# Phase 1 head norms: sums of squares for q, k and the HGRN2 output moved from one fp32 matmul to a split float32r pair

A Trainium2 kernel in raw Bass, reviewed for correctness before it was run.

## The reference

~~~python
import jax, jax.numpy as jnp
from jax import lax
import numpy as np
D_MODEL = 2048
BATCH = 1
SEQ = 512
DEPTH = 1
SB_HEADS = 8
SB_HEAD_DIM = 128
SB_WIDTH = SB_HEADS * SB_HEAD_DIM
SB_BLOCK = 128
HG_HEADS = 8
HG_KEY_DIM = 128
HG_VAL_DIM = 128
HG_K_WIDTH = HG_HEADS * HG_KEY_DIM
HG_V_WIDTH = HG_HEADS * HG_VAL_DIM
HG_CHUNK = 64
IN_COLS = 3 * SB_WIDTH + 2 * HG_K_WIDTH + 2 * HG_V_WIDTH + 2 * D_MODEL
D_FF = 5632
CONV_WIDTH = 3
EPS = 1e-6
kernel_name = "hybrid_stickbreaking_hgrn2_convffn"
def rmsnorm(x, g):
    xf = x.astype(jnp.float32)
    y = xf * lax.rsqrt(jnp.mean(xf * xf, axis=-1, keepdims=True) + EPS)
    return (y * g.astype(jnp.float32)).astype(x.dtype)
def split_heads(a, n_heads):
    b, s, w = a.shape
    return a.reshape(b, s, n_heads, w // n_heads).transpose(0, 2, 1, 3)
def merge_heads(a):
    b, h, s, d = a.shape
    return a.transpose(0, 2, 1, 3).reshape(b, s, h * d)
def stick_breaking_attention(q, k, v):
    seq = q.shape[2]
    scale = SB_HEAD_DIM ** -0.5
    outs = []
    for blk in range(seq // SB_BLOCK):
        t0, t1 = blk * SB_BLOCK, (blk + 1) * SB_BLOCK
        qb = q[:, :, t0:t1].astype(jnp.float32)
        kb = k[:, :, :t1].astype(jnp.float32)
        z = jnp.einsum('bhtd,bhsd->bhts', qb, kb) * scale
        t_idx = t0 + jnp.arange(SB_BLOCK)[:, None]
        s_idx = jnp.arange(t1)[None, :]
        strict = s_idx < t_idx
        log_keep = jnp.where(strict, jax.nn.log_sigmoid(-z), 0.0)
        later = lax.cumsum(log_keep, axis=3, reverse=True) - log_keep
        log_w = jnp.where(strict, jax.nn.log_sigmoid(z) + later, -jnp.inf)
        w = jnp.exp(log_w)
        outs.append(jnp.einsum('bhts,bhsd->bhtd', w, v[:, :, :t1].astype(jnp.float32)))
    return jnp.concatenate(outs, axis=2).astype(v.dtype)
def hgrn2_chunkwise(q, k, v, log_f):
    b_, h_, seq, dk = q.shape
    dv = v.shape[-1]
    n_chunks = seq // HG_CHUNK
    def to_chunks(a):
        return jnp.moveaxis(a.astype(jnp.float32).reshape(b_, h_, n_chunks, HG_CHUNK, a.shape[-1]), 2, 0)
    qc, kc, vc, gc = to_chunks(q), to_chunks(k), to_chunks(v), to_chunks(log_f)
    causal = jnp.tril(jnp.ones((HG_CHUNK, HG_CHUNK), dtype=bool))[:, :, None]
    def step(state, inp):
        qi, ki, vi, gi = inp
        b = jnp.cumsum(gi, axis=2)
        o_inter = jnp.einsum('bhtd,bhde->bhte', qi * jnp.exp(b), state)
        diff = b[:, :, :, None, :] - b[:, :, None, :, :]
        decay = jnp.exp(jnp.where(causal, diff, -jnp.inf))
        scores = jnp.einsum('bhtd,bhsd,bhtsd->bhts', qi, ki, decay)
        o_intra = jnp.einsum('bhts,bhse->bhte', scores, vi)
        b_last = b[:, :, -1:, :]
        k_dec = ki * jnp.exp(b_last - b)
        new_state = jnp.exp(b_last[:, :, 0, :])[..., None] * state + jnp.einsum('bhsd,bhse->bhde', k_dec, vi)
        return new_state, o_inter + o_intra
    state0 = jnp.zeros((b_, h_, dk, dv), jnp.float32)
    _, o = lax.scan(step, state0, (qc, kc, vc, gc))
    return jnp.moveaxis(o, 0, 2).reshape(b_, h_, seq, dv)
def causal_depthwise_conv(a, w, bias):
    seq = a.shape[1]
    a_pad = jnp.pad(a, ((0, 0), (CONV_WIDTH - 1, 0), (0, 0)))
    out = bias
    for j in range(CONV_WIDTH):
        out = out + w[j] * a_pad[:, j:j + seq]
    return out
def setup_inputs(seed: int = 0) -> dict:
    key = jax.random.key(seed)
    ks = jax.random.split(key, 16)
    f32 = jnp.float32
    nrm = lambda k, shape, s: jax.random.normal(k, shape, f32) * s
    return {
        "x": nrm(ks[0], (BATCH, SEQ, D_MODEL), 1.0),
        "g_mix": 1.0 + nrm(ks[1], (DEPTH, D_MODEL), 0.02),
        "w_in": nrm(ks[2], (DEPTH, D_MODEL, IN_COLS), D_MODEL ** -0.5),
        "g_q": 1.0 + nrm(ks[3], (DEPTH, SB_HEAD_DIM), 0.02),
        "g_k": 1.0 + nrm(ks[4], (DEPTH, SB_HEAD_DIM), 0.02),
        "lb_logits": nrm(ks[5], (DEPTH + 1, HG_K_WIDTH), 0.5),
        "g_hg_out": 1.0 + nrm(ks[6], (DEPTH, HG_VAL_DIM), 0.02),
        "p_a": nrm(ks[7], (DEPTH, SB_WIDTH, D_MODEL), SB_WIDTH ** -0.5),
        "p_b": nrm(ks[8], (DEPTH, HG_V_WIDTH, D_MODEL), HG_V_WIDTH ** -0.5),
        "w_o": nrm(ks[9], (DEPTH, D_MODEL, D_MODEL), D_MODEL ** -0.5),
        "g_ffn": 1.0 + nrm(ks[10], (DEPTH, D_MODEL), 0.02),
        "w_up": nrm(ks[11], (DEPTH, D_MODEL, 2 * D_FF), D_MODEL ** -0.5),
        "conv_w": nrm(ks[12], (DEPTH, CONV_WIDTH, 2 * D_FF), CONV_WIDTH ** -0.5),
        "conv_b": nrm(ks[13], (DEPTH, 2 * D_FF), 0.02),
        "w_down": nrm(ks[14], (DEPTH, D_FF, D_MODEL), D_FF ** -0.5),
    }
def reference(x, g_mix, w_in, g_q, g_k, lb_logits, g_hg_out, p_a, p_b, w_o,
              g_ffn, w_up, conv_w, conv_b, w_down):
    splits = [SB_WIDTH, 2 * SB_WIDTH, 3 * SB_WIDTH,
              3 * SB_WIDTH + HG_K_WIDTH, 3 * SB_WIDTH + 2 * HG_K_WIDTH,
              3 * SB_WIDTH + 2 * HG_K_WIDTH + HG_V_WIDTH,
              3 * SB_WIDTH + 2 * HG_K_WIDTH + 2 * HG_V_WIDTH,
              3 * SB_WIDTH + 2 * HG_K_WIDTH + 2 * HG_V_WIDTH + D_MODEL]
    lower_bounds = jnp.cumsum(jax.nn.softmax(lb_logits.astype(jnp.float32), axis=0), axis=0)
    h = x
    for layer in range(DEPTH):
        u = rmsnorm(h, g_mix[layer])
        proj = u @ w_in[layer]
        sb_q, sb_k, sb_v, hg_q, hg_f, hg_i, hg_og, gate_a, gate_b = jnp.split(proj, splits, axis=-1)
        q = rmsnorm(split_heads(sb_q, SB_HEADS), g_q[layer])
        k = rmsnorm(split_heads(sb_k, SB_HEADS), g_k[layer])
        v = split_heads(sb_v, SB_HEADS)
        y_a = merge_heads(stick_breaking_attention(q, k, v))
        lb = lower_bounds[layer].reshape(1, HG_HEADS, 1, HG_KEY_DIM)
        f = lb + (1.0 - lb) * jax.nn.sigmoid(split_heads(hg_f, HG_HEADS).astype(jnp.float32))
        o_b = hgrn2_chunkwise(jax.nn.silu(split_heads(hg_q, HG_HEADS)), 1.0 - f,
                              split_heads(hg_i, HG_HEADS), jnp.log(f))
        o_b = rmsnorm(o_b, g_hg_out[layer])
        y_b = (merge_heads(o_b) * jax.nn.silu(hg_og.astype(jnp.float32))).astype(h.dtype)
        m = jax.nn.sigmoid(gate_a) * (y_a @ p_a[layer]) + jax.nn.sigmoid(gate_b) * (y_b @ p_b[layer])
        h = h + m @ w_o[layer]
        up = rmsnorm(h, g_ffn[layer]) @ w_up[layer]
        up = causal_depthwise_conv(up, conv_w[layer], conv_b[layer])
        gate, val = jnp.split(up, 2, axis=-1)
        h = h + (jax.nn.silu(gate) * val) @ w_down[layer]
    return h
_drawn_inputs = setup_inputs
def setup_inputs(seed=0):
    import zlib
    import numpy as np
    out = dict(_drawn_inputs(seed))
    spreads = {}
    factors = {'g_mix': 4.102,
     'g_q': 28.393,
     'g_k': 26.674,
     'lb_logits': 2.908,
     'g_hg_out': 8.0,
     'g_ffn': 13.263,
     'conv_b': 13.085}
    for name, (base, spread) in spreads.items():
        noise = np.random.default_rng([zlib.crc32(name.encode()), seed]).standard_normal(out[name].shape)
        drawn = base * np.exp(spread * noise) if base else spread * noise
        out[name] = __import__('jax').numpy.asarray(drawn.astype(out[name].dtype))
    for name, factor in factors.items():
        out[name] = (out[name] * factor).astype(out[name].dtype)
    return out
~~~

## The kernel before

This version passed the check below.

Parts that the change does not touch are left out, as marked.

~~~python
import numpy as np
import concourse.bass as bass
from concourse import mybir
F32 = mybir.dt.float32
F32R = mybir.dt.float32r
I32 = mybir.dt.int32
ALU = mybir.AluOpType
ACT = mybir.ActivationFunctionType
P = 128
SEQ = 512
DM = 2048
KT = DM // P
HEADS = 8
FF = 5632
FT = FF // P
EPS = 1e-6
SCALE = float(P) ** -0.5
MASKED = -(2.0 ** 100)
UK = 8
UC = UK * P
WSLOTS = 4
LEAD = 3
NB = SEQ // P
LEVELS = 7
HEAD_UNITS = 22
HEAD_TILES = 11
HEADS_PER_BODY = 2
# ... lines 28 to 31 left out
GROUP = 4
GROUPS = FT // GROUP
UP_UNITS = 4 * GROUP
DOWN_UNITS = KT // 2
# ... lines 36 to 39 left out
GROUP_UNITS = UP_UNITS + DOWN_UNITS
UNITS = START4 + GROUPS * GROUP_UNITS
LAST_DOWN = UNITS - DOWN_UNITS
TILES2 = HEADS * HEAD_TILES
TILES3 = TILES2 + 2 * KT
TILES4 = TILES3 + KT
TILES_BODY4 = TILES4 + 2 * GROUP
GROUP_TILES = 2 * GROUP + KT
TILES_LAST = TILES_BODY4 + (GROUPS - 1) * GROUP_TILES
ROW = [0, 512, 896, 1152, 1280]
P_MIX, P_FFN, P_CONV = 0, KT, 2 * KT
P_LB0 = P_CONV + 2 * FT * 4
P_LB1 = P_LB0 + HEADS
P_GQ = P_LB1 + HEADS
P_GK, P_GH = P_GQ + 1, P_GQ + 2
NPAR = P_GQ + 3
DVE_STEPS1, ACT_STEPS1 = 110, 12
class Steps:
    def __init__(self, eng, sem):
        self.eng, self.sem, self.base, self.n = eng, sem, 0, 0
    def did(self, ins):
        ins.then_inc(self.sem, 1)
        self.n += 1
    def wait(self, back=0):
        self.eng.wait_ge(self.sem, self.base + (self.n - back))
def build_program(nc, x_t, wstream, params, out_t):
    gates_dram = nc.dram_tensor("gates_scratch", (KT, 2, P, SEQ), F32, kind="Internal").ap()
    h_dram = nc.dram_tensor("h_scratch", (P, KT * SEQ), F32, kind="Internal").ap()
    base = (nc.sbuf_base + 63) // 64 * 64
    T = SEQ * 4
    def sb(name, cols, at, dt=F32):
# ... lines 71 to 94 left out
    NZ = ROW[4]
# ... lines 96 to 98 left out
    sp_hi = sb("sp_hi", NZ, R3 + 8 * NZ, F32R)
    xl = sb("xl", LEVELS * SEQ, R3)
    at = R3 + 12 * NZ
    S = sb("S", NB * SEQ, at)
    cq = sb("cq", 6 * P, at + NB * T)
    kc = sb("kc", SEQ, at + NB * T + 4 * 6 * P)
    pre = sb("pre", SEQ, at + NB * T + 4 * 6 * P + T)
    suf = sb("suf", SEQ, at + NB * T + 4 * 6 * P + 2 * T)
    assert at + NB * T + 4 * 6 * P + 3 * T <= R4
    tile = [R4 + j * T for j in range(12)]
    qn, kn, v_in, v_tok = (sb(n, SEQ, tile[j]) for j, n in enumerate(("qn", "kn", "v_in", "v_tok")))
    sq, ms, rs, tmp, r_tok, og = (sb(n, SEQ, tile[4 + j]) for j, n in
                                  enumerate(("sq", "ms", "rs", "tmp", "r_tok", "og")))
    g_out = [sb(f"g_out{j}", SEQ, tile[10 + j]) for j in range(2)]
    g_in = [sb(f"g_in{j}", 2 * SEQ, tile[2 * j]) for j in range(2)]
    xr = [sb(f"xr{j}", SEQ, tile[j]) for j in range(2)]
    hb = [sb(f"hb{j}", SEQ, tile[10 + j]) for j in range(2)]
    PAD = 2
    a_pad = [sb("a_gate", SEQ + PAD, tile[0]), sb("a_val", SEQ + PAD, tile[0] + T + 32)]
    y_gate, y_val = sb("y_gate", SEQ, tile[3]), sb("y_val", SEQ, tile[4])
    c0 = R4 + 12 * T
    par = sb("par", NPAR, c0)
    c0 = (c0 + 4 * NPAR + 31) // 32 * 32
    lb = sb("lb", 4 * HEADS, c0)
    c0 += 16 * HEADS
    gq_s = sb("gq_s", 1, c0)
    wait_cell = sb("wait_cell", 1, c0 + 32)
    c0 += 64
    ident = sb("ident", P, c0)
    ones = sb("ones", P, c0 + 4 * P)
    ntri_r = sb("ntri_r", P, c0 + 8 * P, F32R)
    nones_r = sb("nones_r", P, c0 + 12 * P, F32R)
    ident_r = sb("ident_r", P, c0 + 16 * P, F32R)
    nmask_r = sb("nmask_r", P, c0 + 20 * P, F32R)
    lmask = sb("lmask", LEVELS * 64, c0 + 24 * P)
    assert base + c0 + 24 * P + 4 * LEVELS * 64 <= nc.sbuf_usable_end
    ntri, nones, nmask = (sb(n, P, tile[j]) for j, n in enumerate(("ntri", "nones", "nmask")))
    bank = [nc.alloc_psum_tensor(f"bank{j}", [P, SEQ], F32) for j in range(8)]
    Z = bank[2:6]
    misc_a, misc_b = bank[6], bank[7]
    BANKS2, BANKS3 = [2, 3, 4, 5], [6, 7, 0, 1]
    BANKS4 = [2, 3, 4, 5, 6, 7, 0, 1]
    sem = nc.alloc_semaphore
    w_in_slot = [sem(f"w_in_slot{j}") for j in range(WSLOTS)]
    w_hi_ready, w_ready = sem("w_hi_ready"), sem("w_ready")
    unit_done = sem("unit_done")
    tile_out = sem("tile_out")
    par_in = sem("par_in")
    x_arrived = [sem(f"x_arrived{j}") for j in range(8)]
    const_step, const_ready = sem("const_step"), sem("const_ready")
    u_hi_ready, u_ready, x_sq_ready = sem("u_hi_ready"), sem("u_ready"), sem("x_sq_ready")
    sumsq_ready, rms_sum, rms_ms, rms_rs, rms_step = (
        sem(n) for n in ("sumsq_ready", "rms_sum", "rms_ms", "rms_rs", "rms_step"))
    lb_exp, lb_max = sem("lb_exp"), sem("lb_max")
    sq_ready, ssq_done, ms_ready, rs_ready = sem("sq_ready"), sem("ssq_done"), sem("ms_ready"), sem("rs_ready")
    qk_ready, vt_done, vt_ready = sem("qk_ready"), sem("vt_done"), sem("vt_ready")
    z_done, log1p_ready, sp_ready = sem("z_done"), sem("log1p_ready"), sem("sp_ready")
    sp_hi_ready, sp_lo_ready, c_done, prob_ready = (
        sem("sp_hi_ready"), sem("sp_lo_ready"), sem("c_done"), sem("prob_ready"))
    mix_done, sig_ready, silu_done = sem("mix_done"), sem("sig_ready"), sem("silu_done")
    xl_ready, lev_done, sel_ready, cross_ready = (
        sem("xl_ready"), sem("lev_done"), sem("sel_ready"), sem("cross_ready"))
    yb_ready = sem("yb_ready")
    gate_stored = [sem(f"gate_stored{j}") for j in range(2)]
    y_hi_ready, y_ready = sem("y_hi_ready"), sem("y_ready")
    gate_in = [sem(f"gate_in{j}") for j in range(2)]
    gate_sig, m_raw_ready, m_hi_ready, m_ready = (
# ... lines 166 to 187 left out
    LEVEL_AT = {0: (0, 0), 1: (0, 256), 2: (1, 0), 3: (1, 256), 4: (0, 0), 5: (0, 256), 6: (1, 0)}
    ROUND = [(0, 1, 2, 3), (4, 5, 6)]
    with nc.Block() as block:
        @block.sync
        def _(sp_):
# ... lines 193 to 196 left out
            XC = KT * SEQ // 8
# ... lines 198 to 273 left out
        def _(act):
            steps = Steps(act, act_step)
            def split_hi(n, slot, arrived):
                act.wait_ge(w_in_slot[slot], arrived)
                act.wait_ge(unit_done, n + 1)
                act.activation(w_hi[:, slot * UC:(slot + 1) * UC], w_raw[:, slot * UC:(slot + 1) * UC],
                               ACT.Copy).then_inc(w_hi_ready, 1)
            def split_ahead(start, i, body, p):
                q = p + LEAD
# ... lines 283 to 291 left out
            XC = KT * SEQ // 4
            def squares(c):
                act.activation(x_sq[:, c * XC:(c + 1) * XC], x_in[:, c * XC:(c + 1) * XC],
                               ACT.Square).then_inc(x_sq_ready, 1)
            split_hi(0, 0, 16)
            for c in range(4):
                for k in range(4 * c, 4 * c + 4):
                    if k % 2 == 0:
                        act.wait_ge(x_arrived[k // 2], 16)
                    act.activation(cols(u_hi, k), cols(x_in, k), ACT.Copy,
                                   scale=col(par, P_MIX + k)).then_inc(u_hi_ready, 1)
                if c < LEAD - 1:
                    split_hi(c + 1, c + 1, 16)
                if c > 0:
                    squares(c - 1)
            squares(3)
            act.wait_ge(lb_max, 2)
            act.activation(lb[:, 0:2 * HEADS], lb[:, 2 * HEADS:4 * HEADS], ACT.Exp).then_inc(lb_exp, 1)
            def inv_sqrt_start(ready, value, done):
                act.wait_ge(ready, value)
                steps.did(act.activation(rs[:, :], ms[:, :], ACT.Ln))
                steps.wait()
                act.activation(rs[:, :], rs[:, :], ACT.Exp, scale=-0.5).then_inc(done, 1)
            def phase1_body(i):
                for hh in range(HEADS_PER_BODY):
                    def per(a, b):
                        return i * (HEADS_PER_BODY * a) + (hh * a + b)
                    def tile_ready(t):
                        act.wait_ge(tile_out, per(HEAD_TILES, 2 + t + 1))
                    late = int(isinstance(i, int) and hh == 0)
                    for p in range(HEAD_UNITS):
                        split_ahead(0, i, BODY1, hh * HEAD_UNITS + p)
                        if p == 1 + late:
                            if late:
                                inv_sqrt_start(rms_ms, 1, rms_rs)
                            tile_ready(0)
                            act.activation(sq[:, :], qn[:, :], ACT.Square).then_inc(sq_ready, 1)
                        if p == 2 + late:
                            inv_sqrt_start(ms_ready, per(3, 1), rs_ready)
                        if p == 3:
                            tile_ready(1)
                            act.activation(sq[:, :], kn[:, :], ACT.Square).then_inc(sq_ready, 1)
                        if p == 4:
                            inv_sqrt_start(ms_ready, per(3, 2), rs_ready)
                        if p == 6:
                            act.wait_ge(vt_done, per(2, 1))
                            act.activation(v_tok[:, :], misc_b[:, :], ACT.Copy).then_inc(vt_ready, 1)
                            act.wait_ge(z_done, per(1, 1))
                            for b in range(NB):
                                ins = act.activation(za[:, ROW[b]:ROW[b + 1]], Z[b][:, b * P:SEQ], ACT.Abs)
                            steps.did(ins)
                            steps.wait()
                            steps.did(act.activation(za[:, :], za[:, :], ACT.Exp, scale=-1.0))
                            steps.wait()
                            act.activation(za[:, :], za[:, :], ACT.Ln, bias=1.0).then_inc(log1p_ready, 1)
                        if p == 7:
                            act.wait_ge(sp_ready, per(1, 1))
                            act.activation(sp_hi[:, :], sp[:, :], ACT.Copy).then_inc(sp_hi_ready, 1)
                        if p == 9:
                            act.wait_ge(c_done, per(1, 1))
# ... lines 352 to 356 left out
                            tile_ready(4)
                            act.activation(rs[:, :], qn[:, :], ACT.Sigmoid).then_inc(sig_ready, 1)
                        if p == 10:
                            act.wait_ge(mix_done, per(2, 1))
                            act.activation(cols(y_raw, per(1, 0)), misc_a[:, :], ACT.Copy).then_inc(act_step, 1)
                            steps.n += 1
                        if p == 12:
                            act.wait_ge(vt_done, per(2, 2))
                            act.activation(v_tok[:, :], misc_b[:, :], ACT.Copy).then_inc(vt_ready, 1)
                        if p == 13:
                            tile_ready(6)
                            act.wait_ge(silu_done, per(2, 1))
                            act.activation(rs[:, :], og[:, :], ACT.Sigmoid).then_inc(sig_ready, 1)
                        if p == 15:
                            act.wait_ge(lev_done, per(2, 2))
                            act.activation(S[:, P:SEQ], Z[2][:, 0:3 * P], ACT.Copy)
                            act.activation(S[:, SEQ + 2 * P:2 * SEQ], Z[3][:, 0:2 * P], ACT.Copy)
                            act.activation(S[:, 2 * SEQ + 3 * P:3 * SEQ], Z[3][:, 2 * P:3 * P],
                                           ACT.Copy).then_inc(cross_ready, 1)
                        if p == 17:
                            act.wait_ge(mix_done, per(2, 2))
                            act.activation(cols(y_raw, per(1, HEADS)), misc_b[:, :], ACT.Copy)
                            act.activation(sq[:, :], misc_b[:, :], ACT.Square).then_inc(sq_ready, 1)
                        if p == 18:
                            inv_sqrt_start(ms_ready, per(3, 3), rs_ready)
            phase1_body(0)
            assert steps.n - 1 == ACT_STEPS1, steps.n
            with act.Fori(1, HEADS // HEADS_PER_BODY) as i:
                steps.base, steps.n = i * ACT_STEPS1, 1
                phase1_body(i)
                assert steps.n == ACT_STEPS1 + 1
            steps.base, steps.n = ACT_STEPS1 * (HEADS // HEADS_PER_BODY), 1
            YC = GROUP * SEQ
            for c in range(4):
                if c == 2:
                    act.wait_ge(yb_ready, HEADS)
                if c == 0:
                    steps.wait()
                act.activation(y_hi[:, c * YC:(c + 1) * YC], y_raw[:, c * YC:(c + 1) * YC],
                               ACT.Copy).then_inc(y_hi_ready, 1)
            with act.Fori(0, KT // 2) as i:
                for c in range(2):
                    for p in range(2):
# ... lines 400 to 403 left out
                        if p == 1:
                            act.wait_ge(m_raw_ready, i * 2 + (c + 1))
                            act.activation(cols(m_hi, i * 2 + c), cols(m_raw, i * 2 + c),
                                           ACT.Copy).then_inc(m_hi_ready, 1)
            with act.Fori(0, KT // 2) as i:
                for c in range(2):
                    for p in range(2):
                        split_ahead(START3, i, 2 * 2, 2 * c + p)
                        if p == 1:
# ... lines 413 to 415 left out
                            act.wait_ge(v_ready, i * 2 + (c + 1))
                            act.activation(sq[:, :], hb[c][:, :], ACT.Square).then_inc(h_sq_ready, 1)
            def conv_term(q, t_out, which, conv_col):
                act.wait_ge(tile_out, t_out)
# ... lines 420 to 422 left out
            def up_slot(p, par_g, q0, t0):
# ... lines 424 to 431 left out
                if r == 0 and f > 0:
                    k = par_g * GROUP + f - 1
                    act.wait_ge(s_raw_ready, q0 + f)
                    act.activation(cols(s_hi, k), cols(s_raw, k), ACT.Copy).then_inc(s_hi_ready, 1)
            for p in range(UP_UNITS):
                split_ahead(START4, 0, UP_UNITS, p)
# ... lines 438 to 451 left out
        def _(dve):
            steps = Steps(dve, dve_step)
            def split_lo(n, slot):
                dve.wait_ge(w_hi_ready, n + 1)
                dve.tensor_tensor(w_lo[:, slot * UC:(slot + 1) * UC], w_raw[:, slot * UC:(slot + 1) * UC],
                                  w_hi[:, slot * UC:(slot + 1) * UC].bitcast(F32), ALU.subtract).then_inc(w_ready, 1)
            def split_ahead(start, i, body, p):
                q = p + LEAD
# ... lines 460 to 468 left out
            steps.did(dve.tensor_tensor(lb[:, 0:HEADS], par[:, P_LB0:P_LB0 + HEADS],
                                        par[:, P_LB1:P_LB1 + HEADS], ALU.max))
            steps.wait()
            for j, at_ in enumerate((P_LB0, P_LB1)):
                dve.tensor_tensor(lb[:, (2 + j) * HEADS:(3 + j) * HEADS], par[:, at_:at_ + HEADS],
                                  lb[:, 0:HEADS], ALU.subtract).then_inc(lb_max, 1)
            XC = KT * SEQ // 4
            split_lo(0, 0)
            for c in range(4):
# ... lines 478 to 480 left out
                for k in range(4 * c, 4 * c + 4):
                    dve.wait_ge(u_hi_ready, k + 1)
                    dve.scalar_tensor_tensor(out=cols(u_lo, k), in0=cols(x_in, k), scalar=col(par, P_MIX + k),
                                             in1=cols(u_hi, k).bitcast(F32), op0=ALU.mult,
                                             op1=ALU.subtract).then_inc(u_ready, 1)
                if c < LEAD - 1:
                    split_lo(c + 1, c + 1)
            steps.wait()
            dve.wait_ge(x_sq_ready, 4)
            steps.did(dve.tensor_tensor(x_sq[:, 0:XC], x_sq[:, 0:XC], x_sq[:, 2 * XC:3 * XC], ALU.add))
            steps.wait()
            steps.did(dve.tensor_tensor(x_sq[:, 0:XC], x_sq[:, 0:XC], x_sq[:, 3 * XC:4 * XC], ALU.add))
            steps.wait()
            steps.did(dve.tensor_tensor(x_sq[:, 0:XC // 2], x_sq[:, 0:XC // 2], x_sq[:, XC // 2:XC], ALU.add))
            steps.wait()
            dve.tensor_tensor(sq[:, :], x_sq[:, 0:SEQ], x_sq[:, SEQ:2 * SEQ], ALU.add).then_inc(sumsq_ready, 1)
            dve.wait_ge(const_ready, 1)
            dve.tensor_copy(ident_r[:, :], ident[:, :])
            dve.tensor_copy(ntri_r[:, :], ntri[:, :])
            dve.tensor_copy(nones_r[:, :], nones[:, :])
            steps.did(dve.tensor_copy(nmask_r[:, :], nmask[:, :]))
            dve.wait_ge(lb_exp, 1)
            steps.did(dve.tensor_tensor(lb[:, 2 * HEADS:3 * HEADS], lb[:, 0:HEADS], lb[:, HEADS:2 * HEADS], ALU.add))
            steps.wait()
            steps.did(dve.reciprocal(lb[:, 3 * HEADS:4 * HEADS], lb[:, 2 * HEADS:3 * HEADS]))
            steps.wait()
            steps.did(dve.tensor_tensor(lb[:, 0:HEADS], lb[:, 0:HEADS], lb[:, 3 * HEADS:4 * HEADS], ALU.mult))
            steps.wait()
            steps.did(dve.tensor_scalar(lb[:, HEADS:2 * HEADS], lb[:, 0:HEADS], -1.0, 1.0, ALU.mult, ALU.add))
            STEPS0 = steps.n
            def mean_square(psum, width, done):
                dve.tensor_scalar(ms[:, :], psum[:, :], 1.0 / width, EPS, ALU.mult, ALU.add).then_inc(done, 1)
            def newton(st, out):
                st.did(dve.tensor_tensor(tmp[:, :], rs[:, :], rs[:, :], ALU.mult))
                st.wait()
                st.did(dve.tensor_tensor(tmp[:, :], tmp[:, :], ms[:, :], ALU.mult))
                st.wait()
                st.did(dve.tensor_scalar(tmp[:, :], tmp[:, :], -0.5, 1.5, ALU.mult, ALU.add))
                st.wait()
                st.did(dve.tensor_tensor(out, tmp[:, :], rs[:, :], ALU.mult))
                st.wait()
            rms_steps = Steps(dve, rms_step)
            def token_factor(k, psum):
# ... lines 524 to 527 left out
            def level(L):
                m = 1 << L
                X = halves(xl[:, L * SEQ:(L + 1) * SEQ], m)
                F_, G_ = halves(pre, m), halves(suf, m)
                Q, K = halves(qn, m), halves(kn, m)
# ... lines 533 to 540 left out
                steps.did(dve.tensor_tensor(X[:, :, 1, :], Q[:, :, 1, :], F_[:, :, 1, :], ALU.mult))
                steps.wait(1)
                steps.did(dve.tensor_tensor(F_[:, :, 1, :], F_[:, :, 1, :],
                                            F_[:, :, 0, m - 1:m].broadcast_to((P, g, m)), ALU.mult))
                steps.wait()
            def select(rnd):
                for L in ROUND[rnd]:
# ... lines 548 to 553 left out
                    if rnd == 0 or L != ROUND[rnd][-1]:
                        steps.did(ins)
                        steps.wait()
                        dve.memset(wait_cell[:, :], 0.0)
                if rnd == 0:
# ... lines 559 to 562 left out
            def phase1_body(i):
                for hh in range(HEADS_PER_BODY):
                    def per(a, b):
                        return i * (HEADS_PER_BODY * a) + (hh * a + b)
                    def take(t, out):
                        dve.wait_ge(unit_done, per(HEAD_UNITS, WSLOTS + 2 * t + 2))
                        dve.tensor_tensor(out, bank[(hh * HEAD_TILES + t) % 2][:, :], r_tok[:, :],
                                          ALU.mult).then_inc(tile_out, 1)
                    def normed(k, x, gain):
                        dve.wait_ge(rs_ready, per(3, k))
                        newton(steps, tmp[:, :])
                        return dve.scalar_tensor_tensor(out=x, in0=x, scalar=gain, in1=tmp[:, :],
                                                        op0=ALU.mult, op1=ALU.mult)
                    def gate_out(t):
                        j = (t - 7) % 2
                        stores = per(32, 16 * ((t - 7) // 2))
                        if not isinstance(stores, int) or stores:
                            dve.wait_ge(gate_stored[j], stores)
                        take(t, g_out[j][:, :])
                    late = int(isinstance(i, int) and hh == 0)
                    for p in range(HEAD_UNITS):
                        split_ahead(0, i, BODY1, hh * HEAD_UNITS + p)
                        if p == 1 + late:
                            if late:
                                token_factor(1, misc_b)
                            take(0, qn[:, :])
                        if p == 3:
                            take(1, kn[:, :])
                        if p == 3 + late:
                            normed(1, qn[:, :], gq_s[:, :]).then_inc(qk_ready, 1)
                        if p in (2 + late, 4, 18):
                            k = {2 + late: 1, 4: 2, 18: 3}[p]
                            dve.wait_ge(ssq_done, per(3, k))
                            mean_square(misc_a, P, ms_ready)
                        if p == 5:
                            take(2, v_in[:, :])
                            normed(2, kn[:, :], col(par, P_GK)).then_inc(qk_ready, 1)
                        if p == 7:
                            take(3, pre[:, :])
                            dve.wait_ge(log1p_ready, per(1, 1))
                            for b in range(NB):
# ... lines 604 to 607 left out
                        if p == 8:
                            dve.wait_ge(sp_hi_ready, per(1, 1))
                            dve.tensor_tensor(sp_lo[:, :], sp[:, :], sp_hi[:, :].bitcast(F32),
                                              ALU.subtract).then_inc(sp_lo_ready, 1)
                        if p == 9:
                            take(4, qn[:, :])
                            dve.memset(suf[:, :], 1.0)
                        if p == 10:
# ... lines 616 to 618 left out
                            dve.wait_ge(sig_ready, per(3, 2))
                            dve.tensor_tensor(qn[:, :], qn[:, :], rs[:, :], ALU.mult).then_inc(silu_done, 1)
                            steps.wait()
                            steps.did(dve.tensor_scalar(kn[:, :], pre[:, :], -1.0, 1.0, ALU.mult, ALU.add))
                            steps.wait()
                            dve.wait_ge(silu_done, per(2, 1))
                        if p == 11:
# ... lines 626 to 636 left out
                        if p == 14:
# ... lines 638 to 646 left out
                            steps.did(dve.tensor_tensor(kc[:, 0:3 * P], kn[:, 0:3 * P], suf[:, 0:3 * P], ALU.mult))
                            steps.wait(2)
                            steps.did(dve.tensor_scalar(cq[:, 4 * P:5 * P], cq[:, 5 * P:6 * P],
                                                        pre[:, 3 * P - 1:3 * P], None, ALU.mult))
                            steps.did(dve.tensor_scalar(cq[:, P:2 * P], cq[:, 3 * P:4 * P],
                                                        pre[:, 2 * P - 1:2 * P], None, ALU.mult))
                            steps.wait()
                            dve.tensor_scalar(cq[:, 2 * P:3 * P], cq[:, 4 * P:5 * P],
                                              pre[:, 2 * P - 1:2 * P], None, ALU.mult).then_inc(xl_ready, 1)
                        if p == 16:
                            dve.wait_ge(lev_done, per(2, 2))
                            gate_out(7)
                            select(1)
                        if p == 17:
                            gate_out(8)
                        if p == 19:
                            yb = cols(y_raw, per(1, HEADS))
                            steps.did(normed(3, yb, col(par, P_GH)))
                            steps.wait()
                            dve.wait_ge(silu_done, per(2, 2))
                            dve.tensor_tensor(yb, yb, og[:, :], ALU.mult).then_inc(yb_ready, 1)
                            gate_out(9)
                        if p == 21:
                            gate_out(10)
            phase1_body(0)
            assert steps.n - STEPS0 == DVE_STEPS1, steps.n - STEPS0
            with dve.Fori(1, HEADS // HEADS_PER_BODY) as i:
                steps.base, steps.n = i * DVE_STEPS1, STEPS0
                phase1_body(i)
                assert steps.n == STEPS0 + DVE_STEPS1
            steps.base, steps.n = 0, STEPS0 + DVE_STEPS1 * (HEADS // HEADS_PER_BODY)
            YC = GROUP * SEQ
            for c in range(4):
# ... lines 680 to 682 left out
                dve.tensor_tensor(y_lo[:, c * YC:(c + 1) * YC], y_raw[:, c * YC:(c + 1) * YC],
                                  y_hi[:, c * YC:(c + 1) * YC].bitcast(F32), ALU.subtract).then_inc(y_ready, 1)
            step2 = steps.n
            with dve.Fori(0, KT // 2) as i:
                for c in range(2):
                    for p in range(2):
# ... lines 689 to 695 left out
                        if p == 1:
# ... lines 697 to 701 left out
                            dve.tensor_tensor(cols(m_lo, i * 2 + c), mr, cols(m_hi, i * 2 + c).bitcast(F32),
                                              ALU.subtract).then_inc(m_ready, 1)
            steps.did(dve.memset(og[:, :], 0.0))
            steps.wait()
            acc0 = steps.n
            def phase3_body(i):
                steps.base, steps.n = i * 2, acc0
                for c in range(2):
                    for p in range(2):
                        split_ahead(START3, i, 2 * 2, 2 * c + p)
                        if p == 1:
# ... lines 713 to 720 left out
                            dve.scalar_tensor_tensor(out=cols(v_lo, i * 2 + c), in0=hb[c][:, :],
                                                     scalar=col(par, i * 2 + (P_FFN + c)),
                                                     in1=cols(v_hi, i * 2 + c).bitcast(F32), op0=ALU.mult,
                                                     op1=ALU.subtract).then_inc(v_ready, 1)
                            dve.wait_ge(h_sq_ready, i * 2 + (c + 1))
                            steps.wait()
                            steps.did(dve.tensor_tensor(og[:, :], og[:, :], sq[:, :], ALU.add))
            phase3_body(0)
            with dve.Fori(1, KT // 2) as i:
                phase3_body(i)
            steps.base, steps.n = 0, acc0 + KT
            steps.wait()
            dve.tensor_copy(tmp[:, :], og[:, :]).then_inc(sumsq_ready, 1)
            dve.memset(a_pad[0][:, 0:PAD], 0.0)
# ... lines 735 to 740 left out
            def conv_rest(which, conv_col, started, out_wait):
# ... lines 742 to 744 left out
                steps.did(dve.scalar_tensor_tensor(out=y[:, :], in0=a_pad[which][:, PAD - 1:PAD - 1 + SEQ],
                                                   scalar=col(par, conv_col + 1), in1=y[:, :],
                                                   op0=ALU.mult, op1=ALU.add))
                steps.wait()
                return dve.scalar_tensor_tensor(out=y[:, :], in0=a_pad[which][:, 0:SEQ],
                                                scalar=col(par, conv_col), in1=y[:, :],
                                                op0=ALU.mult, op1=ALU.add)
            def up_slot(p, par_g, q0, t0, u0, tb):
# ... lines 753 to 768 left out
                if r == 0 and f > 0:
                    k = par_g * GROUP + f - 1
                    steps.did(conv_rest(1, (q0 + f - 1) * 4 + (P_CONV + 4 * FT), q0 * 2 + 2 * f,
                                        t0 + (2 + 2 * f)))
                    steps.wait()
                    dve.wait_ge(silu_ready, q0 + f)
                    dve.tensor_tensor(cols(s_raw, k), y_gate[:, :], y_val[:, :], ALU.mult).then_inc(s_raw_ready, 1)
            def lo_part(k):
                dve.tensor_tensor(cols(s_lo, k), cols(s_raw, k), cols(s_hi, k).bitcast(F32),
                                  ALU.subtract).then_inc(s_ready, 1)
            def take_down(d, unit, tb):
                dve.wait_ge(unit_done, unit)
# ... lines 781 to 809 left out
        def _(pe):
            pe.sem_inc(unit_done, WSLOTS)
            def three(out, slot, kk, hi, lo, first, last):
                wh = w_hi[:, slot * UC + kk * P:slot * UC + (kk + 1) * P]
                wl = w_lo[:, slot * UC + kk * P:slot * UC + (kk + 1) * P]
                nc.tensor.matmul(out, wh, hi, start=first, stop=False)
                nc.tensor.matmul(out, wh, lo, start=False, stop=False)
                return nc.tensor.matmul(out, wl, hi, start=False, stop=last)
            def unit(n, slot, b, hi, lo, k0, first, last, ready=None, step=None):
                pe.wait_ge(w_ready, n + 1)
                for kk in range(UK):
                    if ready is not None and kk % step == 0:
                        pe.wait_ge(ready, (k0 + kk) // step + 1)
                    ins = three(bank[b][:, :], slot, kk, cols(hi, k0 + kk), cols(lo, k0 + kk),
                                first and kk == 0, last and kk == UK - 1)
                ins.then_inc(unit_done, 1)
            def sum_squares(out, x):
                return nc.tensor.matmul(out[:, :], ones[:, :], x, start=True, stop=True)
            def to_tokens():
                for b in range(NB):
                    ins = nc.tensor.transpose(misc_b[:, b * P:(b + 1) * P], v_in[:, b * P:(b + 1) * P], ident[:, :])
                ins.then_inc(vt_done, 1)
            def mix(out):
                for b in range(NB):
                    ins = nc.tensor.matmul(out[:, b * P:SEQ], v_tok[:, b * P:(b + 1) * P],
                                           S[:, b * SEQ + b * P:(b + 1) * SEQ], start=b == 0, stop=b == NB - 1,
                                           skip_group_check=True)
                ins.then_inc(mix_done, 1)
            def levels(rnd):
                for L in ROUND[rnd]:
                    m = 1 << L
# ... lines 841 to 847 left out
            def phase1_body(i):
                for hh in range(HEADS_PER_BODY):
# ... lines 850 to 852 left out
                    for p in range(HEAD_UNITS):
                        t, half = divmod(p, 2)
                        if half == 0:
                            pe.wait_ge(tile_out, per(HEAD_TILES, t + 1))
                        unit(per(HEAD_UNITS, p), (hh * HEAD_UNITS + p) % WSLOTS, (hh * HEAD_TILES + t) % 2,
                             u_hi, u_lo, UK * half, half == 0, half == 1,
                             u_ready if isinstance(i, int) and hh == 0 and p < 2 else None, 1)
                        if p == 2 and late:
                            pe.wait_ge(const_step, 1)
                            pe.wait_ge(sumsq_ready, 1)
                            sum_squares(misc_b, sq[:, :]).then_inc(rms_sum, 1)
                        if p in (2 + late, 4, 18):
                            pe.wait_ge(sq_ready, per(3, {2 + late: 1, 4: 2, 18: 3}[p]))
                            sum_squares(misc_a, sq[:, :]).then_inc(ssq_done, 1)
                        if p == 6:
                            if late:
                                pe.wait_ge(const_ready, 1)
                            pe.wait_ge(tile_out, per(HEAD_TILES, 2 + 2 + 1))
                            to_tokens()
                            pe.wait_ge(qk_ready, per(2, 2))
                            for b in range(NB):
                                nc.tensor.matmul(Z[b][:, b * P:SEQ], kn[:, b * P:(b + 1) * P], qn[:, b * P:SEQ],
                                                 start=True, stop=False, skip_group_check=True)
                                ins = nc.tensor.matmul(Z[b][:, b * P:(b + 1) * P], ident_r[:, :], nmask_r[:, :],
                                                       start=False, stop=True, skip_group_check=True)
                            ins.then_inc(z_done, 1)
                        if p == 9:
# ... lines 880 to 923 left out
            with pe.Fori(0, KT // 2) as i:
                for c in range(2):
                    pe.wait_ge(tile_out, i * 2 + (TILES3 + c + 1))
                    for half in range(2):
                        pe.wait_ge(m_ready, UK * (half + 1))
                        unit(i * 4 + (START3 + 2 * c + half), 2 * c + half, BANKS3[c], m_hi, m_lo, UK * half,
                             half == 0, half == 1)
            def up(n0, t0, tb, sum_h=False):
                for t in range(2 * GROUP):
                    pe.wait_ge(tile_out, t0 + (t + 3 - 8))
# ... lines 934 to 937 left out
                    if sum_h and t == 0:
                        pe.wait_ge(sumsq_ready, 2)
                        sum_squares(bank[1], tmp[:, :]).then_inc(rms_sum, 1)
            def down(n0, t0, tb, parity, s_wait):
                pe.wait_ge(s_ready, s_wait)
# ... lines 943 to 964 left out
def weight_stream(w_in, p_a, p_b, w_o, w_up, w_down):
    s = np.empty((UNITS, P, UC), np.float32)
    wi = column_tiles(w_in)
    H = HEADS
# ... lines 969 to 989 left out
def kernel(x, g_mix, w_in, g_q, g_k, lb_logits, g_hg_out, p_a, p_b, w_o, g_ffn, w_up, conv_w, conv_b, w_down):
# ... lines 991 to 1005 left out
    args = [nc.dram_tensor(n, a.shape, F32, kind="ExternalInput").ap() for n, a in arrays.items()]
    out = nc.dram_tensor("out_t", (P, KT * SEQ), F32, kind="ExternalOutput").ap()
# ... lines 1008 to 1011 left out
~~~

## The change

The per-head sums of squares that feed the q, k and HGRN2-output norms were fp32 matmuls against `ones`. The new version has ScalarE square the tile and round it into `sq_hi`. VectorE then writes the remainder `sq_lo` in place over `sq`, and TensorE adds `ones_r` times each part in `misc_a`. This keeps nearly full fp32 accuracy while using the faster float32r path. `sq_hi` borrows tiles that are idle at those points (`og` for q and k, `ms` for the output norm), and a new semaphore `sq_hi_ready` links ScalarE to VectorE.

~~~diff
--- before.py
+++ after.py
@@ -52,9 +52,9 @@
 P_LB1 = P_LB0 + HEADS
 P_GQ = P_LB1 + HEADS
 P_GK, P_GH = P_GQ + 1, P_GQ + 2
 NPAR = P_GQ + 3
-DVE_STEPS1, ACT_STEPS1 = 110, 12
+DVE_STEPS1, ACT_STEPS1 = 110, 18
 class Steps:
     def __init__(self, eng, sem):
         self.eng, self.sem, self.base, self.n = eng, sem, 0, 0
     def did(self, ins):
@@ -108,8 +108,10 @@
     tile = [R4 + j * T for j in range(12)]
     qn, kn, v_in, v_tok = (sb(n, SEQ, tile[j]) for j, n in enumerate(("qn", "kn", "v_in", "v_tok")))
     sq, ms, rs, tmp, r_tok, og = (sb(n, SEQ, tile[4 + j]) for j, n in
                                   enumerate(("sq", "ms", "rs", "tmp", "r_tok", "og")))
+    sq_lo = sb("sq_lo", SEQ, tile[4], F32R)
+    sq_hi = [sb("sq_hi_qk", SEQ, tile[9], F32R), sb("sq_hi_h", SEQ, tile[5], F32R)]
     g_out = [sb(f"g_out{j}", SEQ, tile[10 + j]) for j in range(2)]
     g_in = [sb(f"g_in{j}", 2 * SEQ, tile[2 * j]) for j in range(2)]
     xr = [sb(f"xr{j}", SEQ, tile[j]) for j in range(2)]
     hb = [sb(f"hb{j}", SEQ, tile[10 + j]) for j in range(2)]
@@ -130,9 +132,10 @@
     nones_r = sb("nones_r", P, c0 + 12 * P, F32R)
     ident_r = sb("ident_r", P, c0 + 16 * P, F32R)
     nmask_r = sb("nmask_r", P, c0 + 20 * P, F32R)
     lmask = sb("lmask", LEVELS * 64, c0 + 24 * P)
-    assert base + c0 + 24 * P + 4 * LEVELS * 64 <= nc.sbuf_usable_end
+    ones_r = sb("ones_r", P, c0 + 24 * P + 4 * LEVELS * 64, F32R)
+    assert base + c0 + 28 * P + 4 * LEVELS * 64 <= nc.sbuf_usable_end
     ntri, nones, nmask = (sb(n, P, tile[j]) for j, n in enumerate(("ntri", "nones", "nmask")))
     bank = [nc.alloc_psum_tensor(f"bank{j}", [P, SEQ], F32) for j in range(8)]
     Z = bank[2:6]
     misc_a, misc_b = bank[6], bank[7]
@@ -149,9 +152,9 @@
     u_hi_ready, u_ready, x_sq_ready = sem("u_hi_ready"), sem("u_ready"), sem("x_sq_ready")
     sumsq_ready, rms_sum, rms_ms, rms_rs, rms_step = (
         sem(n) for n in ("sumsq_ready", "rms_sum", "rms_ms", "rms_rs", "rms_step"))
     lb_exp, lb_max = sem("lb_exp"), sem("lb_max")
-    sq_ready, ssq_done, ms_ready, rs_ready = sem("sq_ready"), sem("ssq_done"), sem("ms_ready"), sem("rs_ready")
+    sq_hi_ready, sq_ready, ssq_done, ms_ready, rs_ready = sem("sq_hi_ready"), sem("sq_ready"), sem("ssq_done"), sem("ms_ready"), sem("rs_ready")
     qk_ready, vt_done, vt_ready = sem("qk_ready"), sem("vt_done"), sem("vt_ready")
     z_done, log1p_ready, sp_ready = sem("z_done"), sem("log1p_ready"), sem("sp_ready")
     sp_hi_ready, sp_lo_ready, c_done, prob_ready = (
         sem("sp_hi_ready"), sem("sp_lo_ready"), sem("c_done"), sem("prob_ready"))
@@ -311,8 +314,12 @@
                 act.wait_ge(ready, value)
                 steps.did(act.activation(rs[:, :], ms[:, :], ACT.Ln))
                 steps.wait()
                 act.activation(rs[:, :], rs[:, :], ACT.Exp, scale=-0.5).then_inc(done, 1)
+            def squares_of(x, hi):
+                steps.did(act.activation(sq[:, :], x, ACT.Square))
+                steps.wait()
+                act.activation(hi[:, :], sq[:, :], ACT.Copy).then_inc(sq_hi_ready, 1)
             def phase1_body(i):
                 for hh in range(HEADS_PER_BODY):
                     def per(a, b):
                         return i * (HEADS_PER_BODY * a) + (hh * a + b)
@@ -324,14 +331,14 @@
                         if p == 1 + late:
                             if late:
                                 inv_sqrt_start(rms_ms, 1, rms_rs)
                             tile_ready(0)
-                            act.activation(sq[:, :], qn[:, :], ACT.Square).then_inc(sq_ready, 1)
+                            squares_of(qn[:, :], sq_hi[0])
                         if p == 2 + late:
                             inv_sqrt_start(ms_ready, per(3, 1), rs_ready)
                         if p == 3:
                             tile_ready(1)
-                            act.activation(sq[:, :], kn[:, :], ACT.Square).then_inc(sq_ready, 1)
+                            squares_of(kn[:, :], sq_hi[0])
                         if p == 4:
                             inv_sqrt_start(ms_ready, per(3, 2), rs_ready)
                         if p == 6:
                             act.wait_ge(vt_done, per(2, 1))
@@ -375,9 +382,9 @@
                                            ACT.Copy).then_inc(cross_ready, 1)
                         if p == 17:
                             act.wait_ge(mix_done, per(2, 2))
                             act.activation(cols(y_raw, per(1, HEADS)), misc_b[:, :], ACT.Copy)
-                            act.activation(sq[:, :], misc_b[:, :], ACT.Square).then_inc(sq_ready, 1)
+                            squares_of(misc_b[:, :], sq_hi[1])
                         if p == 18:
                             inv_sqrt_start(ms_ready, per(3, 3), rs_ready)
             phase1_body(0)
             assert steps.n - 1 == ACT_STEPS1, steps.n
@@ -497,8 +504,9 @@
             dve.wait_ge(const_ready, 1)
             dve.tensor_copy(ident_r[:, :], ident[:, :])
             dve.tensor_copy(ntri_r[:, :], ntri[:, :])
             dve.tensor_copy(nones_r[:, :], nones[:, :])
+            dve.tensor_copy(ones_r[:, :], ones[:, :])
             steps.did(dve.tensor_copy(nmask_r[:, :], nmask[:, :]))
             dve.wait_ge(lb_exp, 1)
             steps.did(dve.tensor_tensor(lb[:, 2 * HEADS:3 * HEADS], lb[:, 0:HEADS], lb[:, HEADS:2 * HEADS], ALU.add))
             steps.wait()
@@ -572,8 +580,12 @@
                         dve.wait_ge(rs_ready, per(3, k))
                         newton(steps, tmp[:, :])
                         return dve.scalar_tensor_tensor(out=x, in0=x, scalar=gain, in1=tmp[:, :],
                                                         op0=ALU.mult, op1=ALU.mult)
+                    def squares_lo(k):
+                        dve.wait_ge(sq_hi_ready, per(3, k))
+                        dve.tensor_tensor(sq_lo[:, :], sq[:, :], sq_hi[k == 3][:, :].bitcast(F32),
+                                          ALU.subtract).then_inc(sq_ready, 1)
                     def gate_out(t):
                         j = (t - 7) % 2
                         stores = per(32, 16 * ((t - 7) // 2))
                         if not isinstance(stores, int) or stores:
@@ -585,10 +597,12 @@
                         if p == 1 + late:
                             if late:
                                 token_factor(1, misc_b)
                             take(0, qn[:, :])
+                            squares_lo(1)
                         if p == 3:
                             take(1, kn[:, :])
+                            squares_lo(2)
                         if p == 3 + late:
                             normed(1, qn[:, :], gq_s[:, :]).then_inc(qk_ready, 1)
                         if p in (2 + late, 4, 18):
                             k = {2 + late: 1, 4: 2, 18: 3}[p]
@@ -658,8 +672,9 @@
                             gate_out(7)
                             select(1)
                         if p == 17:
                             gate_out(8)
+                            squares_lo(3)
                         if p == 19:
                             yb = cols(y_raw, per(1, HEADS))
                             steps.did(normed(3, yb, col(par, P_GH)))
                             steps.wait()
@@ -824,8 +839,11 @@
                                 first and kk == 0, last and kk == UK - 1)
                 ins.then_inc(unit_done, 1)
             def sum_squares(out, x):
                 return nc.tensor.matmul(out[:, :], ones[:, :], x, start=True, stop=True)
+            def sum_split_squares(hi):
+                nc.tensor.matmul(misc_a[:, :], ones_r[:, :], hi[:, :], start=True, stop=False)
+                return nc.tensor.matmul(misc_a[:, :], ones_r[:, :], sq_lo[:, :], start=False, stop=True)
             def to_tokens():
                 for b in range(NB):
                     ins = nc.tensor.transpose(misc_b[:, b * P:(b + 1) * P], v_in[:, b * P:(b + 1) * P], ident[:, :])
                 ins.then_inc(vt_done, 1)
@@ -862,9 +880,9 @@
                             pe.wait_ge(sumsq_ready, 1)
                             sum_squares(misc_b, sq[:, :]).then_inc(rms_sum, 1)
                         if p in (2 + late, 4, 18):
                             pe.wait_ge(sq_ready, per(3, {2 + late: 1, 4: 2, 18: 3}[p]))
-                            sum_squares(misc_a, sq[:, :]).then_inc(ssq_done, 1)
+                            sum_split_squares(sq_hi[p == 18]).then_inc(ssq_done, 1)
                         if p == 6:
                             if late:
                                 pe.wait_ge(const_ready, 1)
                             pe.wait_ge(tile_out, per(HEAD_TILES, 2 + 2 + 1))
~~~

## The check

The check is the build for the chip, then a run in the instruction-level simulator with its race detector on. The run must end, and the outputs must be finite and agree with the reference within bounds. The ways it can end:

A. it passes
B. a data race: two accesses to the same memory (SBUF, PSUM or DRAM) that nothing orders, a PSUM bank conflict among them
C. a semaphore race: a wait that different increments can meet, or an increment or clear that is not ordered with a wait and can change what the wait sees
D. deadlock or hang: instructions wait on each other for ever, whether the build finds the cycle, the simulator stops, or the run times out
E. NaN or inf turns up in an output or on the way
F. wrong values: finite, but they differ from the reference by more than the check allows
G. a read of memory that was never written or still holds another tile's data, or an access out of bounds
H. the build refuses the kernel: no space, an operand or instruction that the hardware rules do not allow, or a check of the builder such as low-precision accumulation
I. the chip stops the program with an error

## The review, before the run

**Least trusted: slot p == 3 of the first head.** There `late = int(isinstance(i, int) and hh == 0)` is 1, in `phase1_body(0)` with hh == 0. The change adds a VectorE wait on ScalarE in a slot where ScalarE already waits on VectorE.

ScalarE in program order, late = 1:
- p == 2: `inv_sqrt_start(rms_ms, 1, rms_rs)`, `tile_ready(0)`, `squares_of(qn[:, :], sq_hi[0])`. `sq_hi_ready` becomes 1.
- p == 3: `if p == 2 + late` comes first, so `inv_sqrt_start(ms_ready, per(3, 1), rs_ready)` waits for `ms_ready >= 1`.
- Only after that come `tile_ready(1)` and `squares_of(kn[:, :], sq_hi[0])`, which would make `sq_hi_ready` 2.

VectorE in program order, late = 1:
- p == 2: `token_factor`, `take(0, ...)`, then `squares_lo(1)` with `sq_hi_ready >= 1`. This is met.
- p == 3: `take(1, kn[:, :])`, then `squares_lo(2)`, which waits for `sq_hi_ready >= per(3, 2)` = 2.
- Only after that comes `if p in (2 + late, 4, 18)` with k = 1: wait `ssq_done >= 1`, then `mean_square(misc_a, P, ms_ready)`, the first increment of `ms_ready`.

VectorE therefore needs the second `sq_hi_ready`, which sits behind ScalarE's wait on the first `ms_ready`. That `ms_ready` sits behind VectorE's own wait. Both queues are in order, and in the code shown no other instruction increments either semaphore. TensorE cannot break the cycle: it computes the first sum and raises `ssq_done` to 1, but VectorE never reaches the read. TensorE then starves on `tile_out` or `w_ready`.

The old code had no such cycle. At p == 3 VectorE did `take(1, ...)` and then `mean_square`, with no wait on ScalarE between them.

**Other heads (late = 0).** VectorE issues `mean_square` for k = 1 at p == 2, before `squares_lo(2)` at p == 3. ScalarE's inverse root is also at p == 2. The order is consistent, so only the peeled first head is affected.

**Checked and safe:**
- `sq`/`sq_lo` overlap: ScalarE rewrites `sq` for k only after `ms_ready`, which follows `ssq_done`, so TensorE has finished reading `sq_lo`.
- `sq_hi[0]` over `og`: the previous head's last read of `og` (p == 19) precedes `take(0, ...)` on VectorE, and ScalarE waits for that `tile_out`. TensorE's k read is closed by `ssq_done` at p == 4, and `og` is needed as a tile only later (ScalarE reads it at p == 13).
- `sq_hi[1]` over `ms`: the last k read of `ms` precedes `qk_ready`, and ScalarE writes at p == 17 after `mix_done`. `mean_square` at p == 18 follows `ssq_done`.
- p == 17: VectorE issues `gate_out(8)` before `squares_lo(3)`, and ScalarE's matching work waits on `mix_done` from TensorE. No cycle is visible.
- ScalarE step count: three inverse roots, two `za` steps and one `y_raw` step gave 6 per head, 12 per body. Three new `steps.did` make 9 and 18, so `ACT_STEPS1` matches.
- VectorE step count: `squares_lo` and the `ones_r` copy use no `steps.did`, so 110 stands.
- `ones_r` is written before VectorE's first `sq_ready`, which TensorE awaits.
- PSUM: `start=True` on the high product and `start=False` on the low one form one clean group in `misc_a`.
- dtypes: both moving operands and `ones_r` are written as F32R, following the existing `sp_hi`/`sp_lo` pattern. The remainder keeps precision.
- Space: `ones_r` adds 512 bytes per partition. The assert covers it, but the region offsets are not shown, so a small build risk remains.

Chances: A 2%, B 2%, C 1%, D 90%, E 0.5%, F 1%, G 0.5%, H 3%, I 0%.

Forecast: D

## The result

The version deadlocked.

~~~text
DeadlockException: Deadlock detected!
simulate(): machine quiescent with 57 timeline(s) still parked — deadlock:
  core 0 I-2093: parked on SemWait { wait: SyncWait { sync_type: semaphore, id: 129, ant_name: Some("sq_hi_ready"), wait_mode: sem_ge_imm, wait_value: Some(2), wait_reg: None }, receive_overhead_ns: 7 }
  core 0 I-2095: parked on DeviceAcquire { device: Engine { engine: DVE, component: WAIT_STAGE }, role: OTHER, parts: DeviceParts { mask: 65535, mode: 0 } }
  core 0 I-2097: parked on DeviceAcquire { device: Engine { engine: DVE, component: WAIT_STAGE }, role: OTHER, parts: DeviceParts { mask: 65535, mode: 0 } }
  core 0 I-2099: parked on DeviceAcquire { device: Engine { engine: DVE, component: WAIT_STAGE }, role: OTHER, parts: DeviceParts { mask: 65535, mode: 0 } }
  core 0 I-2101: parked on DeviceAcquire { device: Engine { engine: DVE, component: WAIT_STAGE }, role: OTHER, parts: DeviceParts { mask: 65535, mode: 0 } }
  core 0 I-2103: parked on DeviceAcquire { device: Engine { engine: DVE, component: WAIT_STAGE }, role: OTHER, parts: DeviceParts { mask: 65535, mode: 0 } }
  core 0 I-2105: parked on DeviceAcquire { device: Engine { engine: DVE, component: WAIT_STAGE }, role: OTHER, parts: DeviceParts { mask: 65535, mode: 0 } }
  core 0 I-2107: parked on DeviceAcquire { device: Engine { engine: DVE, component: WAIT_STAGE }, role: OTHER, parts: DeviceParts { mask: 65535, mode: 0 } }
  core 0 I-2109: parked on DeviceAcquire { device: Engine { engine: DVE, component: WAIT_STAGE }, role: OTHER, parts: DeviceParts { mask: 65535, mode: 0 } }
  core 0 I-2117: parked on DeviceAcquire { device: Engine { engine: DVE, component: ISSUE_QUEUE }, role: OTHER, parts: DeviceParts { mask: 65535, mode: 0 } }
  core 0 I-429: parked on SemWait { wait: SyncWait { sync_type: semaphore, id: 132, ant_name: Some("ms_ready"), wait_mode: sem_ge_imm, wait_value: Some(1), wait_reg: None }, receive_overhead_ns: 8 }
  core 0 I-431: parked on DeviceAcquire { device: Engine { engine: Activation, component: WAIT_STAGE }, role: OTHER, parts: DeviceParts { mask: 65535, mode: 0 } }
  core 0 I-433: parked on DeviceAcquire { device: Engine { engine: Activation, component: WAIT_STAGE }, role: OTHER, parts: DeviceParts { mask: 65535, mode: 0 } }
  core 0 I-435: parked on DeviceAcquire { device: Engine { engine: Activation, component: WAIT_STAGE }, role: OTHER, parts: DeviceParts { mask: 65535, mode: 0 } }
  core 0 I-437: parked on DeviceAcquire { device: Engine { engine: Activation, component: WAIT_STAGE }, role: O
~~~

## The repair

A later version passed the same check. Against the failing version:

~~~diff
--- before.py
+++ after.py
@@ -595,25 +595,28 @@
                     for p in range(HEAD_UNITS):
                         split_ahead(0, i, BODY1, hh * HEAD_UNITS + p)
                         if p == 1 + late:
                             if late:
                                 token_factor(1, misc_b)
                             take(0, qn[:, :])
                             squares_lo(1)
                         if p == 3:
                             take(1, kn[:, :])
-                            squares_lo(2)
+                            if not late:
+                                squares_lo(2)
                         if p == 3 + late:
                             normed(1, qn[:, :], gq_s[:, :]).then_inc(qk_ready, 1)
                         if p in (2 + late, 4, 18):
                             k = {2 + late: 1, 4: 2, 18: 3}[p]
                             dve.wait_ge(ssq_done, per(3, k))
                             mean_square(misc_a, P, ms_ready)
+                        if p == 3 and late:
+                            squares_lo(2)
                         if p == 5:
                             take(2, v_in[:, :])
                             normed(2, kn[:, :], col(par, P_GK)).then_inc(qk_ready, 1)
                         if p == 7:
                             take(3, pre[:, :])
                             dve.wait_ge(log1p_ready, per(1, 1))
                             for b in range(NB):
                                 ins = dve.scalar_tensor_tensor(out=sp[:, ROW[b]:ROW[b + 1]], in0=Z[b][:, b * P:SEQ],
                                                                scalar=0.0, in1=za[:, ROW[b]:ROW[b + 1]],
~~~

## Which parts matter

Each of these was run through the same check:

- only the part of the repair at lines 604 to 604 (from `squares_lo(2)`) of the failing version: deadlocked, as before
- only the part of the repair at lines 611 to 611 (from `if p == 5:`) of the failing version: deadlocked, as before

## Why

**The fault.** In the first head of the peeled body, the new VectorE wait for the second square stands before the step that ScalarE needs in order to produce that square. It occurs where `late = int(isinstance(i, int) and hh == 0)` is 1, that is in `phase1_body(0)` with `hh == 0`.

VectorE's order in slot p == 3 there is:
1. `take(1, kn[:, :])`
2. `squares_lo(2)`, which begins with `dve.wait_ge(sq_hi_ready, per(3, k))`
3. the branch `if p in (2 + late, 4, 18)` with k = 1, which waits on `ssq_done` and then issues `mean_square(misc_a, P, ms_ready)`

ScalarE's order in slot p == 3 there is:
1. `if p == 2 + late:`, giving `inv_sqrt_start(ms_ready, per(3, 1), rs_ready)`
2. `tile_ready(1)`
3. `squares_of(kn[:, :], sq_hi[0])`, which ends in `.then_inc(sq_hi_ready, 1)`

With i = 0 and hh = 0, `per(3, 2)` is 2 and `per(3, 1)` is 1. `sq_hi_ready` has been raised once, by `squares_of(qn[:, :], sq_hi[0])` in slot p == 2. VectorE's step 2 needs the second increment, which is ScalarE's step 3. ScalarE's step 3 stands behind its step 1, which needs the first `ms_ready`. That increment is VectorE's step 3, which stands behind its own step 2.

The tool shows both ends. One timeline is parked on `sq_hi_ready` with `wait_value: Some(2)`, followed by entries held at the DVE `WAIT_STAGE`. Another is parked on `ms_ready` with `wait_value: Some(1)`, followed by entries held at the Activation `WAIT_STAGE`.

The old code had no such cycle. ScalarE raised `sq_ready` directly for TensorE, and VectorE had no wait on a ScalarE semaphore between `take(1, kn[:, :])` and `mean_square`; its `ssq_done` wait there rested on the first square.

In the other heads `late` is 0, so `mean_square` for k = 1 comes in slot p == 2, one slot before `squares_lo(2)`. The order is already right there.

**The repair.** It moves one call, in the late head only. `if not late:` removes `squares_lo(2)` from its early place, and `if p == 3 and late:` puts it after `mean_square`. VectorE then raises `ms_ready` to 1, ScalarE finishes the inverse root and squares `kn`, `sq_hi_ready` reaches 2, and VectorE goes on. This is a cure: the cycle is gone, and the version passed the whole check, values included.

Both halves are needed, as the part runs show:
- The part at line 604 alone deadlocked. By the code, the late head then has no `squares_lo(2)` at all, so `sq_ready` stays at 1. TensorE waits for 2 in slot p == 4, and VectorE waits there for `ssq_done` to reach 2, before its next `squares_lo` in slot p == 17.
- The insertion before `if p == 5:` alone deadlocked. The early call is still there, so the first cycle stands unchanged.

The rest of the repair's hunk is context.

Reordering ScalarE instead, so that `kn` is squared before the inverse root, would be a poor choice (not run). In the code shown, the wait on `ms_ready` is what tells ScalarE that TensorE has read `sq_lo` and `sq_hi[0]`, and squaring earlier would overwrite both without that order.

**Not settled.** The message is cut off, so TensorE's place at the stop is not shown; the cycle closes without it. The messages of the two part runs are not printed, so the different cause given for the first rests on the code.

## On a chip

Yes, the kernel would hang on a chip, because the cycle lies in the instruction order and the semaphore values rather than in a rule of the checker. The Trainium skill, "PSUM — Partial Sum Buffer", states that the ScalarE and VectorE queues are strict FIFO, and its page "Debugging Trainium Hangs" lists unsatisfiable semaphore waits as a cause of hangs. No chip run is shown.

## The review in hindsight

The review was right about the outcome and the cycle. It named the slot, both semaphores and both wait values; the tool message repeats the semaphores and the values. The deciding step was to put in `late` = 1 and list each engine's program order for slot p == 3. `2 + late` then falls on 3, so two separate `if` blocks meet in one slot and their textual order matters. Seeing "Only after that come" on both engines closed the cycle.

The step "Other heads (late = 0)" was as useful: it limited the fault to the peeled head, and the repair leaves the other heads' order as it was. The step counts, buffer reuse and PSUM group that it marked safe agree with the repaired version passing with all of those lines unchanged. Its remark that TensorE "starves on `tile_out` or `w_ready`" is not shown by the cut message, and the code points to an earlier stop: in slot p == 4 TensorE waits for `sq_ready` to reach 2, which needs the blocked `squares_lo(2)`. Nothing rests on the remark.

## What to carry to other kernels

When a step that one engine did alone is split into a handoff to a second engine, write out both engines' instruction order around the new wait. Check that the producer does not first wait for something the new waiter issues later. Do this separately for each peeled or shifted trip, since an offset such as `2 + late` can bring two conditional blocks into one slot and make their order in the text decide. When the cure is to move a call, remove it from the old place and add it at the new one: here either half alone still deadlocked.
